# Start of the kernel: first two weight tiles loaded and split in halves, one low part moved to GpSimd, PE warm-up on zeros, first projection products reordered

A Trainium2 kernel in raw Bass, reviewed for correctness before it was run.

## The reference

~~~python
import math
import jax, jax.numpy as jnp
from jax import lax
import numpy as np
D_MODEL = 1024
BATCH = 1
SEQ = 512
DEPTH = 1
HEAD_DIM = 64
MOBA_HEADS = D_MODEL // (2 * HEAD_DIM)
DIFF_HEADS = D_MODEL // (4 * HEAD_DIM)
MOBA_WIDTH = MOBA_HEADS * HEAD_DIM
DIFF_QK_WIDTH = DIFF_HEADS * 2 * HEAD_DIM
DIFF_V_DIM = 2 * HEAD_DIM
DIFF_WIDTH = DIFF_HEADS * DIFF_V_DIM
MIX_WIDTH = MOBA_WIDTH + DIFF_WIDTH
IN_PROJ_WIDTH = 3 * MOBA_WIDTH + 2 * DIFF_QK_WIDTH + DIFF_WIDTH
MOBA_BLOCK = 256
MOBA_TOPK = 3
MOBA_QCHUNK = 32
DENSE_QBLOCK = 128
FFN_HIDDEN = ((8 * D_MODEL + 3 * 256 - 1) // (3 * 256)) * 256
ROPE_THETA = 10000.0
RMS_EPS = 1e-6
kernel_name = "hymba_moba_diffattn_swiglu"
def rms_norm(x, gain):
    xf = x.astype(jnp.float32)
    xf = xf * lax.rsqrt(jnp.mean(xf * xf, axis=-1, keepdims=True) + RMS_EPS)
    return (xf * gain.astype(jnp.float32)).astype(x.dtype)
def rope_tables(seq, dim):
    inv = 1.0 / (ROPE_THETA ** (jnp.arange(0, dim, 2, dtype=jnp.float32) / dim))
    ang = jnp.arange(seq, dtype=jnp.float32)[:, None] * inv[None, :]
    ang = jnp.concatenate([ang, ang], axis=-1)
    return jnp.cos(ang), jnp.sin(ang)
def apply_rope(x, cos, sin):
    half = x.shape[-1] // 2
    rot = jnp.concatenate([-x[..., half:], x[..., :half]], axis=-1)
    return (x.astype(jnp.float32) * cos + rot.astype(jnp.float32) * sin).astype(x.dtype)
def moba_attention(q, k, v):
    B, H, S, D = q.shape
    s_pad = -(-S // MOBA_BLOCK) * MOBA_BLOCK
    pad = ((0, 0), (0, 0), (0, s_pad - S), (0, 0))
    q, k, v = jnp.pad(q, pad), jnp.pad(k, pad), jnp.pad(v, pad)
    nb = s_pad // MOBA_BLOCK
    top_k = min(MOBA_TOPK, nb)
    scale = D ** -0.5
    kb = k.reshape(B, H, nb, MOBA_BLOCK, D)
    vb = v.reshape(B, H, nb, MOBA_BLOCK, D)
    k_mean = jnp.mean(kb.astype(jnp.float32), axis=3).astype(k.dtype)
    b_ix = jnp.arange(B)[:, None, None, None]
    h_ix = jnp.arange(H)[None, :, None, None]
    C = MOBA_QCHUNK
    def chunk(c):
        start = c * C
        blk = start // MOBA_BLOCK
        qc = lax.dynamic_slice_in_dim(q, start, C, axis=2)
        gate = jnp.einsum('bhqd,bhnd->bhqn', qc, k_mean).astype(jnp.float32)
        gate = jnp.where(jnp.arange(nb) < blk, gate, -jnp.inf)
        _, sel = lax.top_k(gate, top_k)
        sel_valid = jnp.arange(top_k) < blk
        k_sel = kb[b_ix, h_ix, sel]
        v_sel = vb[b_ix, h_ix, sel]
        s_sel = jnp.einsum('bhqd,bhqrkd->bhqrk', qc, k_sel).astype(jnp.float32) * scale
        s_sel = jnp.where(sel_valid[:, None], s_sel, -jnp.inf)
        s_sel = s_sel.reshape(B, H, C, top_k * MOBA_BLOCK)
        k_own = lax.dynamic_index_in_dim(kb, blk, axis=2, keepdims=False)
        v_own = lax.dynamic_index_in_dim(vb, blk, axis=2, keepdims=False)
        s_own = jnp.einsum('bhqd,bhkd->bhqk', qc, k_own).astype(jnp.float32) * scale
        q_pos = start + jnp.arange(C)
        k_pos = blk * MOBA_BLOCK + jnp.arange(MOBA_BLOCK)
        s_own = jnp.where(k_pos[None, :] <= q_pos[:, None], s_own, -jnp.inf)
        p = jax.nn.softmax(jnp.concatenate([s_sel, s_own], axis=-1), axis=-1)
        p_sel = p[..., :top_k * MOBA_BLOCK].reshape(B, H, C, top_k, MOBA_BLOCK).astype(v.dtype)
        p_own = p[..., top_k * MOBA_BLOCK:].astype(v.dtype)
        return (jnp.einsum('bhqrk,bhqrkd->bhqd', p_sel, v_sel)
                + jnp.einsum('bhqk,bhkd->bhqd', p_own, v_own))
    outs = lax.map(chunk, jnp.arange(s_pad // C))
    out = outs.transpose(1, 2, 0, 3, 4).reshape(B, H, s_pad, D)
    return out[:, :, :S]
def diff_attention(q, k, v, lam):
    B, H, _, S, D = q.shape
    scale = D ** -0.5
    QB = DENSE_QBLOCK
    k_pos = jnp.arange(S)
    def qblock(i):
        start = i * QB
        qb = lax.dynamic_slice_in_dim(q, start, QB, axis=3)
        s = jnp.einsum('bhmqd,bhmkd->bhmqk', qb, k).astype(jnp.float32) * scale
        mask = k_pos[None, :] <= (start + jnp.arange(QB))[:, None]
        p = jax.nn.softmax(jnp.where(mask, s, -jnp.inf), axis=-1)
        a = p[:, :, 0] - lam * p[:, :, 1]
        return jnp.einsum('bhqk,bhkd->bhqd', a.astype(v.dtype), v)
    outs = lax.map(qblock, jnp.arange(S // QB))
    return outs.transpose(1, 2, 0, 3, 4).reshape(B, H, S, v.shape[-1])
def setup_inputs(seed: int = 0) -> dict:
    key = jax.random.key(seed)
    ks = jax.random.split(key, 17)
    f32 = jnp.float32
    def nrm(k, shape, scale):
        return jax.random.normal(k, shape, f32) * scale
    def gain(k, shape):
        return 1.0 + 0.02 * jax.random.normal(k, shape, f32)
    L = DEPTH
    return {
        "x": jax.random.normal(ks[0], (BATCH, SEQ, D_MODEL), f32),
        "attn_norm": gain(ks[1], (L, D_MODEL)),
        "w_in": nrm(ks[2], (L, D_MODEL, IN_PROJ_WIDTH), D_MODEL ** -0.5),
        "moba_q_norm": gain(ks[3], (L, HEAD_DIM)),
        "moba_k_norm": gain(ks[4], (L, HEAD_DIM)),
        "diff_q_norm": gain(ks[5], (L, HEAD_DIM)),
        "diff_k_norm": gain(ks[6], (L, HEAD_DIM)),
        "lambda_q1": nrm(ks[7], (L, HEAD_DIM), 0.1),
        "lambda_k1": nrm(ks[8], (L, HEAD_DIM), 0.1),
        "lambda_q2": nrm(ks[9], (L, HEAD_DIM), 0.1),
        "lambda_k2": nrm(ks[10], (L, HEAD_DIM), 0.1),
        "diff_subln": gain(ks[11], (L, DIFF_V_DIM)),
        "w_out": nrm(ks[12], (L, MIX_WIDTH, D_MODEL), MIX_WIDTH ** -0.5),
        "ffn_norm": gain(ks[13], (L, D_MODEL)),
        "w_gate": nrm(ks[14], (L, D_MODEL, FFN_HIDDEN), D_MODEL ** -0.5),
        "w_up": nrm(ks[15], (L, D_MODEL, FFN_HIDDEN), D_MODEL ** -0.5),
        "w_down": nrm(ks[16], (L, FFN_HIDDEN, D_MODEL), FFN_HIDDEN ** -0.5),
    }
def reference(x, attn_norm, w_in, moba_q_norm, moba_k_norm, diff_q_norm, diff_k_norm,
              lambda_q1, lambda_k1, lambda_q2, lambda_k2, diff_subln, w_out,
              ffn_norm, w_gate, w_up, w_down):
    B, S, _ = x.shape
    cos, sin = rope_tables(S, HEAD_DIM)
    splits = [MOBA_WIDTH, 2 * MOBA_WIDTH, 3 * MOBA_WIDTH,
              3 * MOBA_WIDTH + DIFF_QK_WIDTH, 3 * MOBA_WIDTH + 2 * DIFF_QK_WIDTH]
    for l in range(DEPTH):
        lambda_init = 0.8 - 0.6 * math.exp(-0.3 * l)
        h = rms_norm(x, attn_norm[l])
        proj = jnp.einsum('bsd,de->bse', h, w_in[l])
        mq, mk, mv, dq, dk, dv = jnp.split(proj, splits, axis=-1)
        mq = rms_norm(mq.reshape(B, S, MOBA_HEADS, HEAD_DIM), moba_q_norm[l]).transpose(0, 2, 1, 3)
        mk = rms_norm(mk.reshape(B, S, MOBA_HEADS, HEAD_DIM), moba_k_norm[l]).transpose(0, 2, 1, 3)
        mv = mv.reshape(B, S, MOBA_HEADS, HEAD_DIM).transpose(0, 2, 1, 3)
        mq, mk = apply_rope(mq, cos, sin), apply_rope(mk, cos, sin)
        moba_out = moba_attention(mq, mk, mv)
        moba_out = moba_out.transpose(0, 2, 1, 3).reshape(B, S, MOBA_WIDTH)
        dq = rms_norm(dq.reshape(B, S, DIFF_HEADS, 2, HEAD_DIM), diff_q_norm[l]).transpose(0, 2, 3, 1, 4)
        dk = rms_norm(dk.reshape(B, S, DIFF_HEADS, 2, HEAD_DIM), diff_k_norm[l]).transpose(0, 2, 3, 1, 4)
        dv = dv.reshape(B, S, DIFF_HEADS, DIFF_V_DIM).transpose(0, 2, 1, 3)
        dq, dk = apply_rope(dq, cos, sin), apply_rope(dk, cos, sin)
        lam = (jnp.exp(jnp.sum(lambda_q1[l].astype(jnp.float32) * lambda_k1[l].astype(jnp.float32)))
               - jnp.exp(jnp.sum(lambda_q2[l].astype(jnp.float32) * lambda_k2[l].astype(jnp.float32)))
               + lambda_init)
        diff_out = diff_attention(dq, dk, dv, lam)
        diff_out = rms_norm(diff_out, diff_subln[l]) * (1.0 - lambda_init)
        diff_out = diff_out.transpose(0, 2, 1, 3).reshape(B, S, DIFF_WIDTH)
        mixed = jnp.concatenate([moba_out, diff_out], axis=-1)
        x = x + jnp.einsum('bse,ed->bsd', mixed, w_out[l])
        h = rms_norm(x, ffn_norm[l])
        g = jnp.einsum('bsd,df->bsf', h, w_gate[l])
        u = jnp.einsum('bsd,df->bsf', h, w_up[l])
        x = x + jnp.einsum('bsf,fd->bsd', jax.nn.silu(g) * u, w_down[l])
    return x
_drawn_inputs = setup_inputs
def setup_inputs(seed=0):
    import zlib
    import numpy as np
    out = dict(_drawn_inputs(seed))
    spreads = {}
    factors = {'attn_norm': 2.757,
     'moba_q_norm': 8.0,
     'moba_k_norm': 8.0,
     'diff_q_norm': 4.857,
     'diff_k_norm': 4.754,
     'lambda_k1': 2.926,
     'lambda_q2': 7.528,
     'lambda_k2': 8.0,
     'diff_subln': 4.741,
     'ffn_norm': 4.152}
    for name, (base, spread) in spreads.items():
        noise = np.random.default_rng([zlib.crc32(name.encode()), seed]).standard_normal(out[name].shape)
        drawn = base * np.exp(spread * noise) if base else spread * noise
        out[name] = __import__('jax').numpy.asarray(drawn.astype(out[name].dtype))
    for name, factor in factors.items():
        out[name] = (out[name] * factor).astype(out[name].dtype)
    return out
~~~

## The kernel before

This version passed the check below.

Parts that the change does not touch are left out, as marked.

~~~python
from contextlib import ExitStack
import concourse.bass as bass
from concourse import mybir
ALU = mybir.AluOpType
ACT = mybir.ActivationFunctionType
AX = mybir.AxisListType
F32 = mybir.dt.float32
F32R = mybir.dt.float32r
U32 = mybir.dt.uint32
P = 128
SEQ = 512
D = 1024
FFN = 2816
HEAD = 64
EPS = 1e-6
BLOCK = 256
TT = SEQ // P
KT = D // P
PAIRS = 8
MOBA_PAIRS = 4
FT = FFN // P
LAMBDA_INIT = 0.8 - 0.6 * 1.0
Q_GAIN, K_GAIN = KT, KT + PAIRS
RSQRT_OPS = 9
CUBIC = 3.0 / 8.0
RSQRT_MAGIC = 0x5F3759DF
MASKED = -(2.0 ** 127)
MS_ROWS = 97
WARM = 4
VISITS = ((0, 1), (2,), (3,))
NV = len(VISITS)
def score_at(qt):
    return 2 * P if qt == 0 else 0
OUT_BANKS = ((0, 1, 7, 2), (4, 5, 6, 3))
G_OUT = 3 * PAIRS
G_FFN = G_OUT + KT
G_DOWN = G_FFN + 2 * FT
TILES = G_DOWN + FT
UNITS = FT // 2
HALF = SEQ // 2
KTH = KT // 2
SLOTS = 4
assert FT % 2 == 0
assert SEQ // BLOCK == 2, "MoBA is causal attention for two blocks only"
RING3 = G_OUT + 3
LOADS_BEFORE = (RING3 // 3 + 1, RING3 // 3 + 1, RING3 // 3 + 1, 2)
# ... lines 47 to 53 left out
ROLES = ("B11", "B21", "B12", "B22")
ORDER = gate_order()
PLACE = {q: n for n, q in enumerate(ORDER)}
PRODUCTS = len(ORDER)
AGAIN = SLOTS
FIRST = ((4, 0, 0), (4, 1, 1), (5, 0, 2), (5, 1, 3), (2, 0, 0), (2, 1, 1), (3, 0, 2), (3, 1, 3))
SUM_ORDER = [(u, n) for u in range(1, UNITS) for n in (1, 2, 3, 4)]
SUM_AT = {s: n + 1 for n, s in enumerate(SUM_ORDER)}
def done(n):
    return n + AGAIN + 1
DOWN = ("P1", "P2", "P5", "P6", "P3", "P7", "P4")
CHUNKS = (UNITS + 1) // 2
STEPS = len(DOWN) * CHUNKS
HOMES = {("B11", c): c for c in range(CHUNKS)} | {("B21", c): 6 + c for c in range(CHUNKS)} | {
    ("B22", c): (12, 13, 6, 7, 8, 9)[c] for c in range(CHUNKS)}
SUM_HALF = UNITS // 2 + 1
# ... lines 70 to 75 left out
def build(nc, x, wt, vec, gain2, lams, ident_in, mask_in, cos_in, sin_in, out):
    with ExitStack() as ctx:
# ... lines 78 to 86 left out
        def sem(name):
            return ctx.enter_context(nc.semaphore(name))
        X, _ = place("residual", [P, TT, D], F32)
        RAW, _ = place("w_raw", [P, 4, D], F32)
# ... lines 91 to 98 left out
        QR, _ = place("q_rotated", [P, SEQ], F32)
        QS, _ = place("q_roped", [P, SEQ], F32)
        KG, _ = place("k_gained", [P, SEQ], F32)
        KR, _ = place("k_rotated", [P, SEQ], F32)
        KS, _ = place("k_roped", [P, SEQ], F32)
        VT, _ = place("v_by_dim", [P, SEQ], F32)
# ... lines 105 to 110 left out
        WO, _ = place("w_out_parts", [P, 2, D], F32R, at_tmp)
        KB = 1024
        SHIFT = 320
        H1, r0 = place("h_parts", [P, KT, 2, SEQ], F32R)
        MIX, r1 = place("mixed_parts", [P, KT, 2, SEQ], F32R)
        SC, _ = place("h2_sum_parts", [P, 5, 2, KTH, HALF], F32R, r0 + SHIFT)
        LATE = [place(f"down_raw_{n}", [P, D], F32, r0 + (4 * n if n < 5 else 34) * KB)[0] for n in range(6)]
        SN, _ = place("hidden_sums", [P, UNITS, HALF], F32, r0 + 22 * KB)
# ... lines 119 to 122 left out
        HID, _ = place("hidden", [P, FT, SEQ], F32, r0 + 62 * KB + SHIFT)
        A1, _ = place("h2_first_parts", [P, 2, KT, HALF], F32R, r0 + 106 * KB + SHIFT)
        AR, _ = place("hidden_parts", [P, SLOTS, 2, SEQ], F32R, r0 + 106 * KB + 512)
# ... lines 126 to 128 left out
        VF, _ = place("v_turned", [P, TT, P], F32, r2)
        QF, _ = place("q_ready", [P, SEQ], F32, r2 + 8 * KB)
        KF, _ = place("k_ready", [P, SEQ], F32, r2 + 10 * KB)
        SQQ, _ = place("q_squared", [P, SEQ], F32, r2 + 16 * KB)
        SQK, _ = place("k_squared", [P, SEQ], F32, r2 + 18 * KB)
        MSR, _ = place("mean_square_rows", [P, 2, HALF], F32, r2 + 2 * KB)
        KBC, _ = place("k_rstd_spread", [P, TT, 2, HEAD], F32, r2 + 20 * KB)
        ON, _ = place("o_normed", [P, TT, P], F32, r2 + 22 * KB)
# ... lines 137 to 142 left out
        SR, _ = place("h2_sums", [P, 4, KTH, HALF], F32, r2 + 2 * KB + SHIFT)
        PT, _ = place("probsT", [P, 2, TT, SEQ], F32, r3)
        JUNK, _ = place("squares", [P, 2, D], F32, r3 + 16 * KB)
        PR0, _ = place("probs_0", [P, 2, SEQ], F32, at_wh + 3 * 4 * D)
        PR1, _ = place("probs_1", [P, 2, SEQ], F32, at_wl + 3 * 4 * D)
        PR = (PR0, PR1)
        VEC = small[:, 0:28]
        IND = small[:, 26:28]
        NA = small[:, 32:48]
        NY = small[:, 64:80]
        NZ = small[:, 80:96]
        RQ = small[:, 96:104]
        SUM = small[:, 104:112]
        RS = small[:, 112:120]
        MX = small[:, 120:128]
        NB = small[:, 128:136]
        SS = small[:, 136:140]
        SO = small[:, 140:144]
        LP = small[:, 144:148]
        MLAM = small[:, 148:149]
        SUBG = small[:, 149:150]
        NL = small[:, 152:156]
        S2 = small[:, 156:160]
        EX = small[:, 160:176]
        EO = small[:, 176:180]
        XR = small[:, 180:184]
        ps = ctx.enter_context(nc.psum_tensor("ps", [P, 8, SEQ], F32))
        x_in = [sem(f"x_in{t}") for t in range(TT)]
        ident_in_s = sem("ident_in")
        small_in = sem("small_in")
        rope_in = sem("rope_in")
        misc_in = sem("misc_in")
        gain2_in = sem("gain2_in")
        raw_in = [sem(f"raw_in{s}") for s in range(4)]
        raw1_in = [sem(f"raw_odd_in{s}") for s in range(4)]
        sums_w = sem("w_sums_ready")
        c_hi = sem("product_hi_ready")
        c_lo = sem("product_lo_ready")
        c_used = sem("product_done")
        h2r_s = sem("h2_evacuated")
        a1_hi, a1_lo = sem("h2_first_hi_ready"), sem("h2_first_lo_ready")
        a2_hi, a2_lo = sem("h2_second_hi_ready"), sem("h2_second_lo_ready")
        ring_used = sem("out_ring_used")
# ... lines 186 to 255 left out
        stored = sem("stored")
        def from_(t, n):
            return not isinstance(t, int) or t >= n
        def turned(t, qt, a, moba):
# ... lines 260 to 268 left out
        def unit_raw_wait(engine, u, role):
# ... lines 270 to 272 left out
            else:
                engine.wait_ge(raw_in[n], 16 * (LOADS_BEFORE[n] + u // 2 + 1))
        def down_raw(role, c):
            home = HOMES[role, c]
# ... lines 277 to 297 left out
        def hidden_source(q, c):
# ... lines 299 to 302 left out
            return hidden_block(rows, tokens, 2 * c, m)
        def hidden_part(s, part):
            m = chunk_pairs(s % CHUNKS)
            return AR[:, s % SLOTS, part, 0:m * HALF].rearrange("p (f q) -> p f q", q=HALF)
        def product_source(n):
# ... lines 308 to 314 left out
            return unit_raw(u, {"Q1": "B11", "Q2": "B21", "Q7": "B12", "Q4": "B21", "Q3": "B22"}[q])
        def bank(q, u):
            if q in ("Q1", "Q6", "Q7", "Q4"):
                return (4, 6)[u % 2]
            return {"Q2": 5, "Q5": 7, "Q3": 7}[q]
        block = ctx.enter_context(nc.Block())
        @block.sync
        def _(sp):
            def load(g, slot, back):
                if back:
                    sp.wait_ge(w_lo, g - (back - 1))
                sp.dma_start(RAW[:, slot], wt[g]).then_inc(raw_in[slot], 16)
            def rotate(dst, src, evac, pool, done, p):
                sp.wait_ge(evac, p * 2 + 2)
                if from_(p, 1):
                    sp.wait_ge(pool, p * 3)
                for b in range(4):
                    sp.dma_start(dst[32 * b:32 * b + 32], src[32 * (b ^ 1):32 * (b ^ 1) + 32]).then_inc(done, 16)
            for t in range(TT):
                sp.dma_start(X[:, t], x[t]).then_inc(x_in[t], 16)
                if t == 1:
                    load(0, 0, 0)
            load(1, 1, 0)
            load(2, 2, 0)
            sp.dma_start(cosT[:], cos_in).then_inc(rope_in, 16)
            sp.dma_start(sinT[:], sin_in).then_inc(rope_in, 16)
            sp.dma_start(mask[:], mask_in).then_inc(misc_in, 16)
            sp.dma_start(LAM0[:], lams).then_inc(misc_in, 16)
            def pair_loads(p):
                load(p * 3 + 3, 0, 3)
                rotate(QR, QG, q_ev, q_step, q_rot, p)
                load(p * 3 + 4, 1, 3)
                rotate(KR, KG, k_ev, k_step, k_rot, p)
                load(p * 3 + 5, 2, 3)
            pair_loads(0)
# ... lines 350 to 354 left out
            def unit_load(u, role):
                n = ROLES.index(role)
                if u == 0:
                    sp.wait_ge(w_lo, G_FFN - 3 + n)
                elif u == 1:
                    sp.wait_ge(wo_s, 2 * TT)
                else:
                    last = {"B11": "Q1", "B21": "Q4", "B12": "Q7", "B22": "Q3"}[role] if u > 2 else role
                    sp.wait_ge(c_lo, PLACE[last, u - 2] + 1)
                    if role == "B11" and u > 2:
                        sp.wait_ge(sums_w, SUM_AT[u - 2, 1])
                g = G_FFN + 4 * u + (role in ("B12", "B22"))
                k = (role in ("B21", "B22")) * KTH * P
                sp.dma_start(unit_raw(u, role).rearrange("p (f n) -> p f n", f=2),
                             wt[g:g + 3:2, :, k:k + KTH * P].rearrange("f p n -> p f n")).then_inc(
                                 (raw_in, raw1_in)[u % 2][n], 16)
            def down_load(role, c):
                home = HOMES[role, c]
                if tenant(home, role) == 2:
                    sp.wait_ge(c_lo, PRODUCTS + step_at("P2", home - 6) + 1)
                elif home < 8:
                    u = UNITS - 2 + home // 4
                    last = ("Q1", "Q4", "Q7", "Q3")[home % 4]
                    sp.wait_ge(c_lo, PLACE[last, u] + 1)
                    if home % 4 == 0:
                        sp.wait_ge(sums_w, SUM_AT[u, 1])
                else:
                    sp.wait_ge(c_used, done(PRODUCTS - 1))
                sp.dma_start(down_raw(role, c).rearrange("p (f n) -> p f n", n=SEQ),
                             down_rows(role, c)).then_inc(down_raw_sem(role, c), 16)
            for u in range(UNITS):
                for role in ROLES:
                    unit_load(u, role)
                if u == 0:
                    sp.wait_ge(o_turn, PAIRS - MOBA_PAIRS)
                    sp.dma_start(G2[:], gain2).then_inc(gain2_in, 16)
            for role in ("B11", "B21", "B22"):
                for c in range(CHUNKS):
                    down_load(role, c)
            for n, (tt, half, added) in enumerate(((0, 0, 1), (1, 0, 1), (0, 1, 2), (1, 1, 2), (2, 1, 3), (3, 1, 3),
                                                   (2, 0, 4), (3, 0, 5))):
                sp.wait_ge(y_add, added)
                sp.dma_start(out[tt, :, half * SEQ:(half + 1) * SEQ],
                             X[:, tt, half * SEQ:(half + 1) * SEQ]).then_inc(stored, 16)
            sp.wait_ge(stored, 16 * 2 * TT)
        @block.gpsimd
        def _(pool):
            def add_to_sums(q, role, c):
                pool.wait_ge(c_lo, PRODUCTS + step_at(q, c) + 1)
                pool.dma_start(down_raw("B11", c).rearrange("p (f n) -> p f n", n=SEQ), down_rows(role, c),
                               accum_op=ALU.add).then_inc(tb_added[c], 16)
            for c in range(CHUNKS):
                add_to_sums("P1", "B12", c)
            for c in range(CHUNKS):
                add_to_sums("P5", "B22", c)
            for c in range(CHUNKS):
                add_to_sums("P6", "B21", c)
            for c in range(CHUNKS):
                pool.wait_ge(c_lo, PRODUCTS + step_at("P3", c) + 1)
                pool.dma_start(down_raw("B22", c).rearrange("p (f n) -> p f n", n=SEQ), down_rows("B12", c),
                               accum_op=ALU.add).then_inc(t3_added[c], 16)
        @block.scalar
        def _(act):
            def split_hi(slot, loads):
                act.wait_ge(raw_in[slot], loads * 16)
                nc.scalar.activation(WH[:, slot], RAW[:, slot], ACT.Copy).then_inc(w_hi, 1)
            def project_hi(p, j):
                if from_(p, 1) or j >= 3:
                    act.wait_ge(w_used, p * 3 + (j - 2))
                split_hi(j % 3, p + (j // 3 + 1))
            def out_hi(g):
                if g == RING3:
                    act.wait_ge(raw_in[3], 16)
                    act.wait_ge(q_step, 3 * PAIRS)
                    act.wait_ge(k_step, 3 * PAIRS)
                    nc.scalar.activation(WO[:, 0], RAW[:, 3], ACT.Copy).then_inc(w_hi, 1)
                else:
                    k = 2 * (g - RING3 - 1)
                    act.wait_ge(raw_in[g % 4], 16 * LOADS_BEFORE[g % 4])
                    act.wait_ge(w_used, G_OUT)
                    nc.scalar.activation(H1[:, k:k + 2, 0], RAW[:, g % 4].rearrange("p (k n) -> p k n", k=2),
                                         ACT.Copy).then_inc(w_hi, 1)
            def product_hi(n):
                if n < SLOTS:
# ... lines 439 to 446 left out
                else:
                    act.wait_ge(sums_w, SUM_AT[u, {"Q5": 1, "Q6": 2, "Q7": 3, "Q4": 4}[q]])
                nc.scalar.activation(WH[:, n % SLOTS], product_source(n), ACT.Copy).then_inc(c_hi, 1)
            def evacuate(p, j, bank, SQ, G, ev, col, evs, o_used):
                act.wait_ge(w_used, p * 3 + (j + 1))
                if from_(p, 1):
                    act.wait_ge(ms_s, p)
                if o_used:
                    act.wait_ge(o_sq, p - (MOBA_PAIRS + 1))
                nc.scalar.activation(SQ[:], ps[:, bank], ACT.Square).then_inc(ev, 1)
                if from_(p, 1):
                    act.wait_ge(evs, p * 3)
                nc.scalar.activation(G[:], ps[:, bank], ACT.Copy, scale=VEC[:, bass.ds(p + col, 1)]).then_inc(ev, 1)
            def q_evac(p, o_used):
                evacuate(p, 0, 0, SQQ, QG, q_ev, Q_GAIN, q_step, o_used)
            def k_evac(p, o_used):
                evacuate(p, 1, 1, SQK, KG, k_ev, K_GAIN, k_step, o_used)
            def v_evac(p):
                act.wait_ge(w_used, p * 3 + 3)
                if from_(p, 1):
                    act.wait_ge(v_turn, p)
                nc.scalar.activation(VT[:], ps[:, 0], ACT.Copy).then_inc(v_ev, 1)
            def mean_square_copy(p):
                act.wait_ge(msr_s, p + 1)
                if from_(p, 1):
                    act.wait_ge(ms_s, p)
                nc.scalar.activation(MSR[0:MS_ROWS], ps[0:MS_ROWS, 6:8, 0:HALF],
                                     ACT.Copy).then_inc(msr_ev, 1)
            def exps(t, v, moba):
                act.wait_ge(nb_s, t * NV + (v + 1))
                for qt in VISITS[v]:
                    W = (qt + 1) * P
                    at = score_at(qt)
                    for a in range(2):
# ... lines 481 to 486 left out
                        nc.scalar.activation(PR[qt % 2][:, a, 0:W], ps[:, 2 + a, at:at + W], ACT.Exp,
                                             bias=NB[:, i:i + 1], scale=RQ[:, i:i + 1],
                                             accum_out=SUM[:, i:i + 1]).then_inc(ex_s, 1)
            def pt_copy(t, qt, moba):
                for a in maps(moba):
# ... lines 492 to 495 left out
                    nc.scalar.activation(PT[:, a, 0:qt + 1, qt * P:(qt + 1) * P],
                                         ps[:, bank, at:at + (qt + 1) * P].rearrange("p (k q) -> p k q", q=P),
                                         ACT.Copy).then_inc(pt_ev, 1)
            def o_squares(t):
                act.wait_ge(pv_s, t + 1)
# ... lines 501 to 505 left out
            def mix_hi(t, moba):
                if moba:
                    act.wait_ge(pv_s, t + 1)
                    nc.scalar.activation(MIX[:, t, 0], ps[:, 6], ACT.Copy).then_inc(mh_s, 1)
                else:
                    act.wait_ge(o_turn, t - (MOBA_PAIRS - 1))
                    nc.scalar.activation(MIX[:, t, 0], ps[:, 6], ACT.Copy, scale=SUBG).then_inc(mh_s, 1)
            def x_squares(t, before):
                act.wait_ge(x_in[t], 16)
                if before:
                    act.wait_ge(x_sq, before)
                nc.scalar.activation(JUNK[:, 0], X[:, t], ACT.Square, accum_out=SS[:, t:t + 1]).then_inc(x_sq, 1)
            act.dma_start(ident[:], ident_in).then_inc(ident_in_s, 16)
            act.dma_start(small[:, 0:28], vec).then_inc(small_in, 16)
            x_squares(0, 0)
            project_hi(0, 0)
            x_squares(2, 1)
            act.wait_ge(small_in, 16)
            for k in range(KT):
                act.wait_ge(x_turned, k + 1)
                nc.scalar.activation(H1[:, k, 0], ps[:, k], ACT.Copy, scale=VEC[:, k:k + 1]).then_inc(hh, 1)
            project_hi(0, 1)
            project_hi(0, 2)
            x_squares(3, 2)
            q_evac(0, False)
            project_hi(0, 3)
            act.wait_ge(lam_dot, 2)
            nc.scalar.activation(LP[:, 2:4], LP[:, 0:2], ACT.Exp).then_inc(lam_exp, 1)
            k_evac(0, False)
            mean_square_copy(0)
            v_evac(0)
            project_hi(0, 4)
            project_hi(1, 2)
            exps(0, 0, True)
# ... lines 540 to 617 left out
            def h2_raw(tt):
                act.wait_ge(h2_turned, tt + 1)
                nc.scalar.activation(H2R[:, :, tt * P:(tt + 1) * P],
                                     ps[:, 0:2].rearrange("p b (k q) -> p (b k) q", q=P),
                                     ACT.Copy).then_inc(h2r_s, 1)
            def first_hi(tt):
                act.wait_ge(h2r_s, tt + 1)
                qs = slice(tt * P, (tt + 1) * P)
                nc.scalar.activation(A1[:, 0, :, qs], H2R[:, :, qs], ACT.Copy).then_inc(a1_hi, 1)
            def second_hi(tt):
                act.wait_ge(h2r_s, tt + 1)
                qs, qr = slice((tt - 2) * P, (tt - 1) * P), slice(tt * P, (tt + 1) * P)
                nc.scalar.activation(SC[:, 3:5, 0, :, qs], H2R[:, :, qr].rearrange("p (b k) q -> p b k q", b=2),
                                     ACT.Copy).then_inc(a2_hi, 1)
            def sum_hi(i, source, ready, n):
                act.wait_ge(ready, n)
                nc.scalar.activation(SC[:, i, 0], source, ACT.Copy).then_inc(sc_hi, 1)
            def keep_q1(u):
                act.wait_ge(c_used, done(PLACE["Q1", u]))
                if u >= 2:
                    act.wait_ge(g0_s, u - 1)
                nc.scalar.activation(C1[:], ps[:, bank("Q1", u)], ACT.Copy).then_inc(c1_s, 1)
            def keep_q16(u):
                act.wait_ge(c_used, done(PLACE["Q6", u]))
                if u >= 3:
                    act.wait_ge(u0_s, u - 2)
                nc.scalar.activation(V2[u % 2][:], ps[:, bank("Q6", u)], ACT.Copy).then_inc(v2_s, 1)
            def keep_q167(u):
                act.wait_ge(c_used, done(PLACE["Q7", u]))
                if u >= 2:
                    act.wait_ge(u1_s, u - 1)
                nc.scalar.activation(V3[:], ps[:, bank("Q7", u)], ACT.Copy).then_inc(v3_s, 1)
            def silu_whole(n, G, sg):
                act.wait_ge(c_used, n)
# ... lines 652 to 655 left out
            def silu_second(u):
                act.wait_ge(c_used, done(PLACE["Q4", u]))
                act.wait_ge(hid_s, 2 * u if u == 1 else 2 * u - 1)
                nc.scalar.activation(G1[:], ps[:, bank("Q4", u)], ACT.Silu).then_inc(sg1_s, 1)
            def down_hi(s):
                n, q, c = PRODUCTS + s, DOWN[s // CHUNKS], s % CHUNKS
# ... lines 662 to 735 left out
        def _(dve):
# ... lines 737 to 762 left out
            def split_lo(slot, n):
                dve.wait_ge(w_hi, n)
                nc.vector.tensor_tensor(WL[:, slot], RAW[:, slot], WH[:, slot].bitcast(F32),
                                        ALU.subtract).then_inc(w_lo, 1)
            def project_lo(p, j):
                split_lo(j % 3, p * 3 + (j + 1))
            def out_lo(g):
                dve.wait_ge(w_hi, g + 1)
                if g == RING3:
                    nc.vector.tensor_tensor(WO[:, 1], RAW[:, 3], WO[:, 0].bitcast(F32), ALU.subtract).then_inc(w_lo, 1)
                else:
                    k = 2 * (g - RING3 - 1)
                    nc.vector.tensor_tensor(H1[:, k:k + 2, 1], RAW[:, g % 4].rearrange("p (k n) -> p k n", k=2),
                                            H1[:, k:k + 2, 0].bitcast(F32), ALU.subtract).then_inc(w_lo, 1)
            def product_lo(n):
                dve.wait_ge(c_hi, n + 1)
                nc.vector.tensor_tensor(WL[:, n % SLOTS], product_source(n), WH[:, n % SLOTS].bitcast(F32),
                                        ALU.subtract).then_inc(c_lo, 1)
            def scales(p):
                dve.wait_ge(ms_s, p + 1)
# ... lines 783 to 797 left out
            def rope_cos(p, G, S, ev, step):
                dve.wait_ge(ev, p * 2 + 2)
                nc.vector.tensor_tensor(S[:], G[:], cosT[:], ALU.mult).then_inc(step, 1)
            def rope_sin(p, R, S, ready, rot, step):
                dve.wait_ge(rot, p * 64 + 64)
                nc.vector.tensor_tensor(R[:], R[:], sinT[:], ALU.mult).then_inc(step, 1)
                dve.wait_ge(step, p * 3 + 2)
                nc.vector.tensor_tensor(ready[:], S[:], R[:], ALU.add).then_inc(step, 1)
            def q_rope(p):
                if from_(p, 1):
# ... lines 808 to 848 left out
            def norm(t, v, moba):
# ... lines 850 to 859 left out
                for qt in VISITS[v]:
                    W = (qt + 1) * P
# ... lines 862 to 876 left out
                y = rsqrt(SO, TT, 1.0 / P, o_newton, t - MOBA_PAIRS, EO)
                nc.vector.tensor_tensor(ON[:], ps[:, 6].rearrange("p (t d) -> p t d", t=TT), y.unsqueeze(2).broadcast_to([P, TT, P]),
                                        ALU.mult).then_inc(on_s, 1)
            def mix_lo(t, moba):
                dve.wait_ge(mh_s, t + 1)
                if moba:
                    nc.vector.tensor_tensor(MIX[:, t, 1], ps[:, 6], MIX[:, t, 0].bitcast(F32),
                                            ALU.subtract).then_inc(ml_s, 1)
                else:
                    nc.vector.scalar_tensor_tensor(out=MIX[:, t, 1], in0=ps[:, 6], scalar=SUBG,
                                                   in1=MIX[:, t, 0].bitcast(F32), op0=ALU.mult,
                                                   op1=ALU.subtract).then_inc(ml_s, 1)
            dve.wait_ge(x_in[1], 16)
            nc.vector.scalar_tensor_tensor(out=JUNK[:, 1], in0=X[:, 1], scalar=1.0, in1=X[:, 1], op0=ALU.mult,
                                           op1=ALU.mult, accum_out=SS[:, 1:2]).then_inc(x_sq_dve, 1)
            project_lo(0, 0)
            dve.wait_ge(small_in, 16)
            for k in range(KT):
                dve.wait_ge(hh, k + 1)
                nc.vector.scalar_tensor_tensor(out=H1[:, k, 1], in0=ps[:, k], scalar=VEC[:, k:k + 1],
                                               in1=H1[:, k, 0].bitcast(F32), op0=ALU.mult,
                                               op1=ALU.subtract).then_inc(hl, 1)
            project_lo(0, 1)
            project_lo(0, 2)
            dve.wait_ge(x_sq, 3)
            dve.wait_ge(x_sq_dve, 1)
            y = rsqrt(SS, TT, 1.0 / D, x_newton, 0)
            for half in range(2):
                nc.vector.tensor_scalar(EX.rearrange("p (a j s f) -> p f a j s", a=2, j=2, s=2)[:, half],
                                        NA[:, 2 * half:2 * half + 2].unsqueeze(1).unsqueeze(3).broadcast_to([P, 2, 2, 2]),
                                        EPS, None, ALU.mult).then_inc(ex_ready, 1)
            nc.vector.tensor_copy(XR, y).then_inc(xr_s, 1)
            dve.wait_ge(misc_in, 32)
            for j in range(2):
                step(nc.vector.tensor_tensor(LAM0[:, 2 * j * HEAD:(2 * j + 1) * HEAD],
# ... lines 912 to 1011 left out
            mix_lo(PAIRS - 1, False)
            def add_residual(half, tt):
                dve.wait_ge(wo_s, TT * half + tt + 1)
                at = (slice(None), tt, slice(half * SEQ, (half + 1) * SEQ))
                nc.vector.tensor_tensor(X[at], ps[:, OUT_BANKS[half][tt]], X[at], ALU.add).then_inc(res, 1)
            def first_lo(tt):
                dve.wait_ge(a1_hi, tt + 1)
                qs = slice(tt * P, (tt + 1) * P)
                nc.vector.tensor_tensor(A1[:, 1, :, qs], H2R[:, :, qs], A1[:, 0, :, qs].bitcast(F32),
                                        ALU.subtract).then_inc(a1_lo, 1)
            def second_lo(tt):
                dve.wait_ge(a2_hi, tt - 1)
                qs, qr = slice((tt - 2) * P, (tt - 1) * P), slice(tt * P, (tt + 1) * P)
                nc.vector.tensor_tensor(SC[:, 3:5, 1, :, qs], H2R[:, :, qr].rearrange("p (b k) q -> p b k q", b=2),
                                        SC[:, 3:5, 0, :, qs].bitcast(F32), ALU.subtract).then_inc(a2_lo, 1)
            def sums(tt):
                dve.wait_ge(h2r_s, tt + 1)
# ... lines 1029 to 1107 left out
            def hidden_sum_1(part):
# ... lines 1109 to 1111 left out
                nc.vector.tensor_tensor(SN[:, first:first + count], hidden_block(0, 1, first, count),
                                        hidden_block(1, 1, first, count), ALU.subtract).then_inc(s1_s, 1)
            def hidden_sum_3(part):
                first, count = part_pairs(part)
                dve.wait_ge(s1_s, part)
                nc.vector.tensor_tensor(hidden_block(0, 1, first, count), hidden_block(0, 0, first, count),
                                        hidden_block(0, 1, first, count), ALU.subtract).then_inc(s3_s, 1)
            def hidden_sum_2(part):
                first, count = part_pairs(part)
                dve.wait_ge(al_s, step_at("P5", (first + count - 1) // 2) + 1)
                nc.vector.tensor_tensor(SN[:, first:first + count], SN[:, first:first + count],
                                        hidden_block(0, 0, first, count), ALU.subtract).then_inc(s2_s_, 1)
            def hidden_sum_4(part):
                first, count = part_pairs(part)
                dve.wait_ge(al_s, step_at("P6", (first + count - 1) // 2) + 1)
                nc.vector.tensor_tensor(SN[:, first:first + count], SN[:, first:first + count],
                                        hidden_block(1, 0, first, count), ALU.add).then_inc(s4_s, 1)
            def fold(q, tokens, half, banks, op, added):
                dve.wait_ge(c_used, done(PRODUCTS + step_at(q, CHUNKS - 1)))
                at = (slice(None), slice(2 * tokens, 2 * tokens + 2), slice(half * SEQ, (half + 1) * SEQ))
                if op == ALU.add:
                    nc.vector.tensor_tensor(X[at], X[at], ps[:, banks:banks + 2], ALU.add).then_inc(added, 1)
                else:
                    nc.vector.tensor_tensor(X[at], X[at], ps[:, banks:banks + 2], ALU.subtract).then_inc(added, 1)
            product_lo(0)
            product_lo(1)
# ... lines 1138 to 1231 left out
            for t in range(2):
                dve.wait_ge(y_done, t + 1)
                at = (slice(None), 2 + t, slice(0, SEQ))
                nc.vector.tensor_tensor(X[at], ps[:, 6 + t], X[at], ALU.add).then_inc(y_add, 1)
        @block.tensor
        def _(pe):
            def product(dst, lh, ll, rh, rl, start, stop):
                nc.tensor.matmul(dst, lh, rh, start=start, stop=False, skip_group_check=True)
                nc.tensor.matmul(dst, lh, rl, start=False, stop=False, skip_group_check=True)
                return nc.tensor.matmul(dst, ll, rh, start=False, stop=stop, skip_group_check=True)
            def project(p, n):
                j, k = divmod(n, KT)
                if k == 0:
                    pe.wait_ge(w_hi, p * 3 + (j + 1))
                    pe.wait_ge(w_lo, p * 3 + (j + 1))
                    if j == 0 and from_(p, 1):
                        pe.wait_ge(v_ev, p)
                    if j == 1 and from_(p, 1):
                        pe.wait_ge(k_ev, p * 2)
                    if j == 2:
                        pe.wait_ge(q_ev, p * 2 + 2)
                if j == 0 and not from_(p, 1):
                    pe.wait_ge(hh, k + 1)
                    pe.wait_ge(hl, k + 1)
                w = slice(k * P, (k + 1) * P)
                ins = product(ps[:, j % 2], WH[:, j, w], WL[:, j, w], H1[:, k, 0], H1[:, k, 1], k == 0, k == KT - 1)
                if k == KT - 1:
                    ins.then_inc(w_used, 1)
# ... lines 1260 to 1294 left out
            def scores(t, v):
# ... lines 1296 to 1302 left out
                for qt in VISITS[v]:
                    W = (qt + 1) * P
# ... lines 1305 to 1309 left out
            def turn_p(t, qt, moba, squares_of=None):
                for a in maps(moba):
# ... lines 1312 to 1324 left out
                    ins.then_inc(pt_s, 1)
            def heads_out(t, part, moba):
                if part == 0:
                    pe.wait_ge(pt_ev, turned(t, TT - 1, 1 if moba else 0, moba))
# ... lines 1329 to 1346 left out
            def turn_o(t):
# ... lines 1348 to 1350 left out
                ins.then_inc(o_turn, 1)
            def w_out(half, tt, k):
                cs = slice((k % 2) * SEQ, (k % 2 + 1) * SEQ)
                g = G_OUT + KT // 2 * half + k // 2
                if half == 1:
                    wh, wl = H1[:, k, 0], H1[:, k, 1]
                elif g < RING3:
                    wh, wl = WH[:, k // 2, cs], WL[:, k // 2, cs]
                else:
                    wh, wl = WO[:, 0, cs], WO[:, 1, cs]
                pe.wait_ge(w_lo, g + 1)
                pe.wait_ge(ml_s, k + 1)
                qs = slice(tt * P, (tt + 1) * P)
                ins = product(ps[:, OUT_BANKS[half][tt]], MIX[:, k, 0, qs], MIX[:, k, 1, qs], wh, wl, k == 0, k == KT - 1)
                if (half, tt, k) == (0, TT - 1, KT - 3):
                    ins.then_inc(ring_used, 1)
                if k == KT - 1:
                    ins.then_inc(wo_s, 1)
            pe.wait_ge(ident_in_s, 16)
            for n in range(WARM):
                nc.tensor.matmul(ps[:, 0, 0:P], ident[:], ident[:], start=True, stop=True)
            for tt in range(TT):
                pe.wait_ge(x_in[tt], 16)
                for k in range(KT):
                    ins = nc.tensor.transpose(ps[:, k, tt * P:(tt + 1) * P], X[:, tt, k * P:(k + 1) * P], ident[:])
                    if tt == TT - 1:
                        ins.then_inc(x_turned, 1)
            for n in range(12):
                project(0, n)
            pe.wait_ge(hl, KT)
            for n in range(12, 17):
                project(0, n)
            squares_ready(0)
            mean_square_rows(0)
            for n in range(17, 19):
                project(0, n)
            mean_squares(0)
            for n in range(19, 24):
                project(0, n)
            def filler(p):
                done = [0]
                def fill(n):
                    for m in range(done[0], done[0] + n):
                        project(p, m)
# ... lines 1395 to 1422 left out
            turn_p(0, 3, True, 1)
            mean_square_rows(1)
            fill(3)
            mean_squares(1)
            fill(4)
            spread_k(1)
            heads_out(0, 0, True)
            heads_out(0, 1, True)
            scores(1, 0)
            turn_v(1)
            with pe.Fori(1, MOBA_PAIRS) as t:
                fill = filler(t + 1)
                fill(6)
                scores(t, 1)
                turn_p(t, 0, True)
                turn_p(t, 1, True)
                fill(5)
                scores(t, 2)
                turn_p(t, 2, True)
                fill(6)
                turn_p(t, 3, True, t + 1)
                mean_square_rows(t + 1)
                fill(3)
                mean_squares(t + 1)
                fill(4)
                spread_k(t + 1)
                heads_out(t, 0, True)
                heads_out(t, 1, True)
                scores(t + 1, 0)
                turn_v(t + 1)
            fill = filler(5)
            fill(6)
            scores(4, 1)
            turn_p(4, 0, False)
            turn_p(4, 1, False)
# ... lines 1458 to 1533 left out
            def first_product(i):
# ... lines 1535 to 1539 left out
                pe.wait_ge(c_lo, slot + 1)
                pe.wait_ge(res, {4: TT + 1, 5: TT + 2, 2: TT, 3: 2 * TT}[bank])
                for f in range(2):
                    if (i, f) == (0, 1):
# ... lines 1544 to 1608 left out
            TAIL = 2
# ... lines 1610 to 1631 left out
def kernel(**inputs):
# ... lines 1633 to 1654 left out
    for p in range(PAIRS):
        kind = "moba" if p < MOBA_PAIRS else "diff"
        vec[:, 8 + p] = _np.tile(a[kind + "_q_norm"][0], 2)
        vec[:, 16 + p] = _np.tile(a[kind + "_k_norm"][0], 2)
# ... lines 1659 to 1662 left out
    cos = _np.tile(_np.cos(ang), (4, 1)).astype(f32)
    sin = _np.tile(_np.concatenate([-_np.sin(ang), _np.sin(ang)]), (2, 1)).astype(f32)
# ... lines 1665 to 1679 left out
    args = [nc.dram_tensor(n, v.shape, _mybir.dt.from_np(v.dtype), kind="ExternalInput").ap() for n, v in arrays.items()]
    out = nc.dram_tensor("out", (TT, P, D), _mybir.dt.float32, kind="ExternalOutput").ap()
# ... lines 1682 to 1685 left out
~~~

## The change

The change shortens the time before the first projection runs at full rate. The first two weight tiles arrive and are split into high and low parts by halves, GpSimd computes tile 0's low part, and TensorE starts tile 0 with its high-part passes, then interleaves the halves of tiles 0 and 1. Warm-up matmuls read a zeroed scratch instead of waiting for the identity, and two more run just before the last transpose. The pair loop also moves one projection product ahead of each of its first three attention steps, with the same total.

~~~diff
--- before.py
+++ after.py
@@ -25,11 +25,13 @@
 CUBIC = 3.0 / 8.0
 RSQRT_MAGIC = 0x5F3759DF
 MASKED = -(2.0 ** 127)
 MS_ROWS = 97
-WARM = 4
+WARM = 9
+IDLE = 2
 VISITS = ((0, 1), (2,), (3,))
 NV = len(VISITS)
+FIRST_HALF, SECOND_HALF = slice(0, D // 2), slice(D // 2, D)
 def score_at(qt):
     return 2 * P if qt == 0 else 0
 OUT_BANKS = ((0, 1, 7, 2), (4, 5, 6, 3))
 G_OUT = 3 * PAIRS
@@ -169,8 +171,12 @@
         ps = ctx.enter_context(nc.psum_tensor("ps", [P, 8, SEQ], F32))
         x_in = [sem(f"x_in{t}") for t in range(TT)]
         ident_in_s = sem("ident_in")
         small_in = sem("small_in")
+        half_in = [sem(f"w_half_in{j}") for j in range(2)]
+        half_hi, half_lo = sem("w_half_hi_ready"), sem("w_half_lo_ready")
+        first_lo_s = sem("w_first_lo_ready")
+        zero_s = sem("zeros_ready")
         rope_in = sem("rope_in")
         misc_in = sem("misc_in")
         gain2_in = sem("gain2_in")
         raw_in = [sem(f"raw_in{s}") for s in range(4)]
@@ -329,13 +335,18 @@
                 if from_(p, 1):
                     sp.wait_ge(pool, p * 3)
                 for b in range(4):
                     sp.dma_start(dst[32 * b:32 * b + 32], src[32 * (b ^ 1):32 * (b ^ 1) + 32]).then_inc(done, 16)
+            def load_half(j):
+                sp.dma_start(RAW[:, j, FIRST_HALF], wt[j, :, FIRST_HALF]).then_inc(half_in[j], 16)
+            def load_rest(j):
+                sp.dma_start(RAW[:, j, SECOND_HALF], wt[j, :, SECOND_HALF]).then_inc(raw_in[j], 16)
             for t in range(TT):
                 sp.dma_start(X[:, t], x[t]).then_inc(x_in[t], 16)
-                if t == 1:
-                    load(0, 0, 0)
-            load(1, 1, 0)
+            load_half(0)
+            load_half(1)
+            load_rest(0)
+            load_rest(1)
             load(2, 2, 0)
             sp.dma_start(cosT[:], cos_in).then_inc(rope_in, 16)
             sp.dma_start(sinT[:], sin_in).then_inc(rope_in, 16)
             sp.dma_start(mask[:], mask_in).then_inc(misc_in, 16)
@@ -402,8 +413,12 @@
             def add_to_sums(q, role, c):
                 pool.wait_ge(c_lo, PRODUCTS + step_at(q, c) + 1)
                 pool.dma_start(down_raw("B11", c).rearrange("p (f n) -> p f n", n=SEQ), down_rows(role, c),
                                accum_op=ALU.add).then_inc(tb_added[c], 16)
+            for half, ready in ((FIRST_HALF, half_hi), (SECOND_HALF, w_hi)):
+                pool.wait_ge(ready, 1)
+                nc.gpsimd.tensor_tensor(WL[:, 0, half], RAW[:, 0, half], WH[:, 0, half].bitcast(F32),
+                                        ALU.subtract).then_inc(first_lo_s, 1)
             for c in range(CHUNKS):
                 add_to_sums("P1", "B12", c)
             for c in range(CHUNKS):
                 add_to_sums("P5", "B22", c)
@@ -517,15 +532,23 @@
                 nc.scalar.activation(JUNK[:, 0], X[:, t], ACT.Square, accum_out=SS[:, t:t + 1]).then_inc(x_sq, 1)
             act.dma_start(ident[:], ident_in).then_inc(ident_in_s, 16)
             act.dma_start(small[:, 0:28], vec).then_inc(small_in, 16)
             x_squares(0, 0)
-            project_hi(0, 0)
-            x_squares(2, 1)
+            x_squares(1, 1)
             act.wait_ge(small_in, 16)
+            def early_hi(j, half):
+                act.wait_ge(half_in[j] if half == FIRST_HALF else raw_in[j], 16)
+                ins = nc.scalar.activation(WH[:, j, half], RAW[:, j, half], ACT.Copy)
+                ins.then_inc(half_hi if half == FIRST_HALF else w_hi, 1)
             for k in range(KT):
                 act.wait_ge(x_turned, k + 1)
                 nc.scalar.activation(H1[:, k, 0], ps[:, k], ACT.Copy, scale=VEC[:, k:k + 1]).then_inc(hh, 1)
-            project_hi(0, 1)
+                if k == 0:
+                    early_hi(0, FIRST_HALF)
+                if k == 3:
+                    early_hi(1, FIRST_HALF)
+                    early_hi(0, SECOND_HALF)
+            early_hi(1, SECOND_HALF)
             project_hi(0, 2)
             x_squares(3, 2)
             q_evac(0, False)
             project_hi(0, 3)
@@ -885,19 +908,33 @@
                 else:
                     nc.vector.scalar_tensor_tensor(out=MIX[:, t, 1], in0=ps[:, 6], scalar=SUBG,
                                                    in1=MIX[:, t, 0].bitcast(F32), op0=ALU.mult,
                                                    op1=ALU.subtract).then_inc(ml_s, 1)
-            dve.wait_ge(x_in[1], 16)
-            nc.vector.scalar_tensor_tensor(out=JUNK[:, 1], in0=X[:, 1], scalar=1.0, in1=X[:, 1], op0=ALU.mult,
-                                           op1=ALU.mult, accum_out=SS[:, 1:2]).then_inc(x_sq_dve, 1)
-            project_lo(0, 0)
+            nc.vector.memset(QS[:, 0:P], 0.0).then_inc(zero_s, 1)
+            dve.wait_ge(x_in[2], 16)
+            nc.vector.scalar_tensor_tensor(out=JUNK[:, 1], in0=X[:, 2], scalar=1.0, in1=X[:, 2], op0=ALU.mult,
+                                           op1=ALU.mult, accum_out=SS[:, 2:3]).then_inc(x_sq_dve, 1)
             dve.wait_ge(small_in, 16)
+            def early_lo(j, half):
+                if half == FIRST_HALF:
+                    dve.wait_ge(half_hi, j + 1)
+                else:
+                    dve.wait_ge(w_hi, j + 1)
+                ins = nc.vector.tensor_tensor(WL[:, j, half], RAW[:, j, half], WH[:, j, half].bitcast(F32),
+                                              ALU.subtract)
+                if half == FIRST_HALF:
+                    ins.then_inc(half_lo, 1)
+                else:
+                    ins.then_inc(w_lo, 2)
             for k in range(KT):
                 dve.wait_ge(hh, k + 1)
                 nc.vector.scalar_tensor_tensor(out=H1[:, k, 1], in0=ps[:, k], scalar=VEC[:, k:k + 1],
                                                in1=H1[:, k, 0].bitcast(F32), op0=ALU.mult,
                                                op1=ALU.subtract).then_inc(hl, 1)
-            project_lo(0, 1)
+                if k == 3:
+                    early_lo(1, FIRST_HALF)
+            dve.wait_ge(first_lo_s, 2)
+            early_lo(1, SECOND_HALF)
             project_lo(0, 2)
             dve.wait_ge(x_sq, 3)
             dve.wait_ge(x_sq_dve, 1)
             y = rsqrt(SS, TT, 1.0 / D, x_newton, 0)
@@ -1240,11 +1277,19 @@
                 nc.tensor.matmul(dst, lh, rl, start=False, stop=False, skip_group_check=True)
                 return nc.tensor.matmul(dst, ll, rh, start=False, stop=stop, skip_group_check=True)
             def project(p, n):
                 j, k = divmod(n, KT)
-                if k == 0:
+                early = not from_(p, 1) and j < 2
+                if early and k == 0:
+                    pe.wait_ge(half_hi, j + 1)
+                    pe.wait_ge(half_lo, j)
+                if early and j == 0 and k == KTH:
+                    pe.wait_ge(w_hi, 1)
+                    pe.wait_ge(first_lo_s, 2)
+                elif k == (KTH if early else 0):
                     pe.wait_ge(w_hi, p * 3 + (j + 1))
                     pe.wait_ge(w_lo, p * 3 + (j + 1))
+                if k == 0:
                     if j == 0 and from_(p, 1):
                         pe.wait_ge(v_ev, p)
                     if j == 1 and from_(p, 1):
                         pe.wait_ge(k_ev, p * 2)
@@ -1365,22 +1410,40 @@
                 if (half, tt, k) == (0, TT - 1, KT - 3):
                     ins.then_inc(ring_used, 1)
                 if k == KT - 1:
                     ins.then_inc(wo_s, 1)
+            def idle(n, bank, at):
+                for _ in range(n):
+                    nc.tensor.matmul(ps[:, bank, at:at + P], QS[:, 0:P], QS[:, 0:P], start=True, stop=True)
+            pe.wait_ge(zero_s, 1)
+            idle(WARM, 0, 0)
             pe.wait_ge(ident_in_s, 16)
-            for n in range(WARM):
-                nc.tensor.matmul(ps[:, 0, 0:P], ident[:], ident[:], start=True, stop=True)
             for tt in range(TT):
                 pe.wait_ge(x_in[tt], 16)
                 for k in range(KT):
+                    if (tt, k) == (TT - 1, KT - 1):
+                        idle(IDLE, k, tt * P)
                     ins = nc.tensor.transpose(ps[:, k, tt * P:(tt + 1) * P], X[:, tt, k * P:(k + 1) * P], ident[:])
                     if tt == TT - 1:
                         ins.then_inc(x_turned, 1)
-            for n in range(12):
+            def first_pass(k, weights, part, start):
+                w = slice(k * P, (k + 1) * P)
+                nc.tensor.matmul(ps[:, 0], weights[:, 0, w], H1[:, k, part], start=start, stop=False, skip_group_check=True)
+            pe.wait_ge(hl, 1)
+            pe.wait_ge(half_hi, 1)
+            first_pass(0, WH, 0, True)
+            first_pass(0, WH, 1, False)
+            pe.wait_ge(hh, 2)
+            first_pass(1, WH, 0, False)
+            pe.wait_ge(hl, 2)
+            first_pass(1, WH, 1, False)
+            pe.wait_ge(first_lo_s, 1)
+            first_pass(0, WL, 0, False)
+            first_pass(1, WL, 0, False)
+            for n in (*range(2, 4), *range(8, 12), *range(4, 8), *range(12, 16)):
                 project(0, n)
             pe.wait_ge(hl, KT)
-            for n in range(12, 17):
-                project(0, n)
+            project(0, 16)
             squares_ready(0)
             mean_square_rows(0)
             for n in range(17, 19):
                 project(0, n)
@@ -1431,9 +1494,9 @@
             scores(1, 0)
             turn_v(1)
             with pe.Fori(1, MOBA_PAIRS) as t:
                 fill = filler(t + 1)
-                fill(6)
+                fill(7)
                 scores(t, 1)
                 turn_p(t, 0, True)
                 turn_p(t, 1, True)
                 fill(5)
@@ -1441,9 +1504,9 @@
                 turn_p(t, 2, True)
                 fill(6)
                 turn_p(t, 3, True, t + 1)
                 mean_square_rows(t + 1)
-                fill(3)
+                fill(2)
                 mean_squares(t + 1)
                 fill(4)
                 spread_k(t + 1)
                 heads_out(t, 0, True)
~~~

## The check

The check is the build for the chip, then a run in the instruction-level simulator with its race detector on. The run must end, and the outputs must be finite and agree with the reference within bounds. The ways it can end:

A. it passes
B. a data race: two accesses to the same memory (SBUF, PSUM or DRAM) that nothing orders, a PSUM bank conflict among them
C. a semaphore race: a wait that different increments can meet, or an increment or clear that is not ordered with a wait and can change what the wait sees
D. deadlock or hang: instructions wait on each other for ever, whether the build finds the cycle, the simulator stops, or the run times out
E. NaN or inf turns up in an output or on the way
F. wrong values: finite, but they differ from the reference by more than the check allows
G. a read of memory that was never written or still holds another tile's data, or an access out of bounds
H. the build refuses the kernel: no space, an operand or instruction that the hardware rules do not allow, or a check of the builder such as low-precision accumulation
I. the chip stops the program with an error

## The review, before the run

**RAW, WH and WL, slot 0.** The halves land on separate semaphores, `half_in[0]` and `raw_in[0]`, and `early_hi` waits on the matching one. GpSimd waits `half_hi` 1, then `w_hi` 1. ACT's first `w_hi` increment is `early_hi(0, SECOND_HALF)`, so that wait means the right half.

- `load(3, 0, 3)` refills RAW slot 0 after `w_lo` ≥ 1. The first `w_lo` increment is now `ins.then_inc(w_lo, 2)`, issued behind `dve.wait_ge(first_lo_s, 2)`, so GpSimd has finished reading.
- `project_hi(0, 3)` overwrites WH slot 0 after `w_used` ≥ 1. That comes from `project(0, 7)`, after PE waited `first_lo_s` 2.
- `project_lo(0, 3)` overwrites WL slot 0 after `w_hi` 4, which lies behind the same `w_used`.

**Slot 1.** DVE writes both low halves. PE waits `half_hi` 2 and `half_lo` 1 at n=8, and `w_hi` 2 and `w_lo` 2 at n=12. `load(4, 1, 3)` needs `w_lo` 2, which follows both DVE reads in DVE order.

**Counts.** `w_hi` reaches 1, 2, 3 as before. `w_lo` goes 0, 2, 3, so every later total is unchanged. `half_hi` ends at 2, `half_lo` at 1 and `first_lo_s` at 2, each with one producing engine. `raw_in[0]` and `raw_in[1]` still receive 16 for the first load.

**Bank 0.** `pe.wait_ge(hl, 1)` precedes the `start=True` matmul. DVE had waited `hh` 1, so both readers of bank 0 are done. The separate passes give high·high, high·low and low·high for k=0 and 1, the same three terms as `product`. There is one start, and the stop is at n=7. Products 2 and 3 still wait `hh` and `hl` k+1.

**Bank 1.** n=8 starts after n=3 waited `hl` 4, so transposed block 1 has been read and H1 blocks 0–3 are ready. Blocks 4–7 are covered by n=4..7 before n=12..15. `w_used` becomes 1 at n=7 and 2 at n=15, matching `q_evac` and `k_evac`. n=16 still waits `q_ev` 2 before reusing bank 0.

**Zeros in QS.** DVE clears columns 0–127 on all partitions and PE waits `zero_s`. `rope_cos` rewrites QS only after `q_ev` 2, which follows `w_used` 1 and so both idle groups. The two extra matmuls write bank 7, columns 384–511, immediately before the transpose that overwrites them. ACT reads bank 7 only after `x_turned` 8. Their start flag clears written-bits, not the other transposed data; the PSUM page of the Trainium skill states this.

**Squares.** ACT does tiles 0, 1 and 3; DVE does tile 2 into `SS[:, 2:3]`. `x_sq` still reaches 3 and `x_sq_dve` reaches 1. JUNK halves remain one per engine.

**Cycles.** ACT's early work waits only on DMA, its own `x_sq` and `x_turned`; PE finishes the transposes needing from ACT only the load of `ident`, which ACT issues before any wait. DVE at k=3 waits `half_hi` 2, which ACT posts needing nothing from DVE but the earlier memset behind `zero_s`. GpSimd depends only on ACT. No cycle is found.

**Pair loop.** 7+5+6+2+4 = 24, as 6+5+6+3+4 was. The moved products are n=6, 11 and 17, with k=6, 3 and 1. None has a wait or an increment, and no group boundary crosses an attention step.

**Shapes and names.** `wt[j, :, FIRST_HALF]` and the RAW slice are both 128 by 512. Slice equality selects the correct branch. `early` is false for loop registers and for p ≥ 1.

**Least trust.** `ins.then_inc(w_lo, 2)` on a compute instruction: the Trainium skill's overview gives compute increments as 1, and the visible code has no precedent for 2. The count logic is sound if the builder accepts it. Next is GpSimd producing a float32r output; the arithmetic is an ordinary fp32 subtraction on SBUF operands. The six added semaphores are unlikely to exhaust the 256 on the core, of which some are reserved, though part of the list is not shown.

Chances: A 81%, B 5%, C 2%, D 2%, E 1%, F 2%, G 1%, H 5%, I 1%.

Forecast: A

## The result

The version passed the check. It also gave the right result on a Trainium2 chip.

## Which parts matter

Each of these was run through the same check:

- the change without its part at lines 333 to 406 (from `for t in range(TT):`) of the kernel before: deadlocked ("DeadlockException: Deadlock detected! / simulate(): machine quiescent with 37 timeline(s) still parked — deadlock: /   core 0 I-123: parked on SemWait { wait: SyncWait { sync_type: semaphore, id: 149, ant_name: Some("w_lo_ready"), wait_mode: sem_ge_imm, wait_value: Some(1), wait_reg: None }, receive_overhead_ns: 0 }")
- the change without its part at lines 1378 to 1445 (from `for n in range(12):`) of the kernel before: read memory that it had not written, or went out of bounds ("RuntimeError: Attempt to read data for sbuf tensor w_lo_52 (id: 9) accessed memory that's uninitialized")

## Why

The change holds because each half tile has its own ready signal or its own count on one, and each reader waits for the half it uses.

**Low part of tile 0.** GpSimd now writes WL slot 0. `project` does not guard the first half of it: for j=0 and k=0 its only waits for the weight tile are `half_hi` 1 and `half_lo` 0 (`hh` 1 and `hl` 1 cover H1), and `first_lo_s` appears only at k = `KTH`. The guard is in the new PE sequence, `pe.wait_ge(first_lo_s, 1)`. It stands before `first_pass(0, WL, 0, False)` and, in PE order, before n=2 and n=3. The second half is guarded at n=4 by `pe.wait_ge(first_lo_s, 2)`.

The run that kept the old PE order decides this. There `for n in range(12): project(0, n)` goes straight to a full `product`, whose third matmul reads WL. It stopped on an uninitialised read of `w_lo_52`. The message names the tensor, not the slot; `project(0, 0)` is the first reader in code order. The six passes and the new waits in `project` therefore belong together.

**Loads and the GpSimd part.** The run without lines 333 to 406 loses both the half loads and the GpSimd subtraction.

- ACT posts `hh` 1 at k=0, then stops in `early_hi(0, FIRST_HALF)` on `half_in[0]`, which nothing raises.
- DVE stops at k=1 on `hh` 2. Its first `w_lo` increment, in `early_lo(1, SECOND_HALF)`, stands after that loop and behind `dve.wait_ge(first_lo_s, 2)`.
- SP issues the first loads, then reaches `load(p * 3 + 3, 0, 3)`, which at p=0 waits `w_lo` ≥ 1.

The tool shows a wait on `w_lo_ready` for 1. Among the printed lines, that SP load fits. SP waits for DVE, DVE for ACT, and ACT for an increment that no longer exists. This is a missing producer, not a cycle.

**The count of `w_lo`.** `ins.then_inc(w_lo, 2)` comes after GpSimd has finished both halves of tile 0, and it accounts for tiles 0 and 1 together. SP may then refill RAW slots 0 and 1, and every later wait keeps its old number. An increment of 1 would leave later totals one short (not run). Keeping GpSimd on `first_lo_s` leaves `w_lo` with one producing engine; raising `w_lo` from both engines with no wait between the two increments would let either count first (not run).

**PSUM bank reuse.** `pe.wait_ge(hl, 1)` comes before the `start=True` pass into bank 0. DVE waits `hh` 1 before raising `hl`, so both readers of transposed block 0 are done. n=8 starts bank 1 after n=3 waited `hl` 4. Waiting only for `hh` 1 would let PE overwrite bank 0 under DVE's read (not run).

**Zeros.** `memset(QS[:, 0:P], 0.0)` precedes PE through `zero_s`. `rope_cos` rewrites QS only after `q_ev` 2, which follows `w_used` 1 and so both idle groups. The two idle matmuls in bank 7 write zeros to columns that the next transpose overwrites.

**Not settled.** Each run removed several edits at once, the second also the new `fill(7)` and `fill(2)`. Neither isolates the `w_lo` increment of 2, the bank waits, the idle matmuls or the pair-loop counts. No timing is shown, so whether the start is faster is unknown.

## On a chip

The version also gave the right result on a Trainium2 chip, so values are not in doubt for that run. Speed remains open: the SBUF page of the Trainium skill says a VectorE instruction with two SBUF inputs contends with a GpSimd instruction that reads SBUF, and the code now lets GpSimd's subtractions run beside a DVE instruction of that kind, `early_lo(1, FIRST_HALF)`. No measurement of that overlap is shown.

## The review in hindsight

The forecast of A was right. The deciding step was the treatment of `w_lo`: the review saw that the first increment is 2, that it stands behind `dve.wait_ge(first_lo_s, 2)`, and that every later total is therefore unchanged. The refill of RAW slot 0 was closed with that same line.

One place was left open. For WL slot 0 the review quoted the wait for `first_lo_s` 2 and the end count of 2, but never `pe.wait_ge(first_lo_s, 1)`. It checked that the separate passes give "the same three terms as `product`", which is about values, not about when the low half is written. Reading `project` for j=0 and k=0 shows that no wait there covers WL, so the line in the PE sequence carries it alone. The run with the old PE order stopped on an uninitialised read of that tensor, which fits this gap.

The least trust went to the increment of 2 on a compute instruction and to GpSimd writing a float32r output. Both were accepted by the build and the simulator. Naming them was fair, since nothing visible gave a precedent for the first.

## What to carry to other kernels

When a helper's waits are thinned because a new caller waits in its place, list every operand the helper reads and find the wait that now covers each one; calling that helper in the old order read unwritten memory here. When work moves to another engine, follow every semaphore the old producer raised and check that its later totals are unchanged. When a load is split into parts with their own signals, check that each new signal has a producer, because in the run without the half loads and the GpSimd part, waits for increments that were gone ended in a deadlock report.
